# A change to a kernel

A Trainium2 kernel in raw Bass. Each change is traced through the code before it is run; then its result is given, and at the end why.

## The inputs

From the reference program:

~~~python
D_MODEL = 2048
BATCH = 1
SEQ = 256
DEPTH = 2
DEC_BATCH = 8
DEC_SEQ = 8
PAST_LEN = 2048
PAGE_SIZE = 128
N_MIXERS = 2
N_ATTN_LAYERS = (DEPTH + 1) // 2
N_POOL_LAYERS = DEPTH // 2
N_HEADS = 8
HEAD_DIM = D_MODEL // N_HEADS // 2
V_DIM = 2 * HEAD_DIM
N_META = 16
POOL_WINDOWS = (2, 4, 8, 16)
N_POOL_GROUPS = len(POOL_WINDOWS)
POOL_GROUP_DIM = D_MODEL // N_POOL_GROUPS
POOL_STATE = max(POOL_WINDOWS) - 1
D_FF = ((8 * D_MODEL + 3 * 256 - 1) // (3 * 256)) * 256
Q_BLOCK = 128
RMS_EPS = 1e-6
SUBLN_EPS = 1e-5
NEG_INF = -1e30
kernel_name = "hybrid_diffattn_pool_decoder_step"
_drawn_inputs = setup_inputs
def setup_inputs(seed: int = 0) -> dict:
    key = jax.random.key(seed)
    ks = jax.random.split(key, 24)
    n_pages = PAST_LEN // PAGE_SIZE
    n_pool_pages = (DEC_BATCH * n_pages * 5 + 3) // 4
    f32 = jnp.float32
    nrm = lambda k, s, sc: jax.random.normal(k, s, f32) * sc
    page_table = jax.random.permutation(ks[5], n_pool_pages)[:DEC_BATCH * n_pages]
    page_table = page_table.reshape(DEC_BATCH, n_pages).astype(jnp.int32)
    return {
        "x_prompt": nrm(ks[0], (BATCH, SEQ, D_MODEL), 1.0),
        "x_sample": nrm(ks[1], (DEC_BATCH, DEC_SEQ, D_MODEL), 1.0),
        "cache_k": nrm(ks[2], (N_ATTN_LAYERS, n_pool_pages, PAGE_SIZE, 2 * N_HEADS, HEAD_DIM), 1.0),
        "cache_v": nrm(ks[3], (N_ATTN_LAYERS, n_pool_pages, PAGE_SIZE, N_HEADS, V_DIM), 1.0),
        "state_pool": nrm(ks[4], (N_POOL_LAYERS, DEC_BATCH, POOL_STATE, D_MODEL), 1.0),
        "page_table": page_table,
        "meta_tokens": nrm(ks[6], (N_META, D_MODEL), 1.0),
        "mix_norm": 1.0 + nrm(ks[7], (DEPTH, D_MODEL), 0.1),
        "ffn_norm": 1.0 + nrm(ks[8], (DEPTH, D_MODEL), 0.1),
        "final_norm": 1.0 + nrm(ks[9], (D_MODEL,), 0.1),
        "w_qkv": nrm(ks[10], (N_ATTN_LAYERS, D_MODEL, 3 * D_MODEL), D_MODEL ** -0.5),
        "lambda_q1": nrm(ks[11], (N_ATTN_LAYERS, HEAD_DIM), 0.1),
        "lambda_k1": nrm(ks[12], (N_ATTN_LAYERS, HEAD_DIM), 0.1),
        "lambda_q2": nrm(ks[13], (N_ATTN_LAYERS, HEAD_DIM), 0.1),
        "lambda_k2": nrm(ks[14], (N_ATTN_LAYERS, HEAD_DIM), 0.1),
        "subln_gain": 1.0 + nrm(ks[15], (N_ATTN_LAYERS, V_DIM), 0.1),
        "w_o": nrm(ks[16], (N_ATTN_LAYERS, D_MODEL, D_MODEL), D_MODEL ** -0.5),
        "w_pool": nrm(ks[17], (N_POOL_LAYERS, N_POOL_GROUPS, POOL_GROUP_DIM, POOL_GROUP_DIM), POOL_GROUP_DIM ** -0.5),
        "pool_scale": 1.0 + nrm(ks[18], (N_POOL_LAYERS, D_MODEL), 0.1),
        "w_gate_up": nrm(ks[19], (DEPTH, D_MODEL, 2 * D_FF), D_MODEL ** -0.5),
        "w_down": nrm(ks[20], (DEPTH, D_FF, D_MODEL), D_FF ** -0.5),
    }
def setup_inputs(seed=0):
    import zlib
    import numpy as np
    out = dict(_drawn_inputs(seed))
    spreads = {}
    factors = {'lambda_q2': 64.0, 'lambda_k2': 27.384}
    for name, (base, spread) in spreads.items():
        noise = np.random.default_rng([zlib.crc32(name.encode()), seed]).standard_normal(out[name].shape)
        drawn = base * np.exp(spread * noise) if base else spread * noise
        out[name] = __import__('jax').numpy.asarray(drawn.astype(out[name].dtype))
    for name, factor in factors.items():
        out[name] = (out[name] * factor).astype(out[name].dtype)
    return out
~~~

## The kernel

This version passes the check below. Parts that the changes do not touch are left out, as marked.

~~~python
from contextlib import ExitStack
import numpy as np
import concourse.bass as bass
from concourse import mybir
F32 = mybir.dt.float32
F32R = mybir.dt.float32r
I32 = mybir.dt.int32
ALU = mybir.AluOpType
ACT = mybir.ActivationFunctionType
AX = mybir.AxisListType
P = 128
D = 2048
# ... lines 13 to 33 left out
BLOCKS = FC // 4
U_K = 0
U_Q = U_K + 16
U_V = U_Q + 16
# ... lines 38 to 153 left out
def trunk(nc, x_prompt, x_sample, cache_k, cache_v, state_pool, page_table, meta_tokens, mix_norm, ffn_norm,
# ... lines 155 to 159 left out
    with ctx:
# ... lines 161 to 306 left out
        kflat = cache_k.rearrange("a n k j d -> (a n k) (j d)")
        vflat = cache_v.rearrange("a n k h e -> (a n k) (h e)")
        wqkv = w_qkv.rearrange("a k n -> (a k) n")
        wo = w_o.rearrange("a k n -> (a k) n")
        block = ctx.enter_context(nc.Block())
        AHEAD = {0: U_K + 1}
        NORM_GAIN = {1: "ffn0", 2: "mix1", 3: "ffn1", 4: "final"}
        GROUPS = ((0, 8), (8, 12), (12, 16))
        def squares_n(k, c):
            return len(GROUPS) + DC * (k - 1) + c + 1
        def sums_n(k, c):
            return len(GROUPS) + (DC - 1) * (k - 1) + c
        def gain_of(k, c):
            return gains[:, GK[NORM_GAIN[k]] + c:GK[NORM_GAIN[k]] + c + 1]
        def norm_n(k, c):
            return DC * (k // 2 if k % 2 == 0 else (k + 1) // 2) + c + 1
        def chunk_done(k, c):
            if k == 2 or k == 4:
                b = 4 + c % 4
                return bank_free[b], bank_n("f0" if k == 2 else "f1", b, 4 * (BLOCKS - 1) + c // 4) + 1
            if k == 3:
                b = c % 8
                return bank_free[b], bank_n("pg", b, c // 8) + 1
            b = c % 4
            return bank_free[b], bank_n({0: "in", 1: "wo"}[k], b, c // 4) + 1
        def y_set(n):
            quad, tile = n // 3, n % 3
            return y_tm[0:(128, 128, TS)[tile], tile, 512 * quad:512 * quad + 512]
        def y_rows(n):
            quad, tile = n // 3, n % 3
            yp = y_prompt.rearrange("b t d -> (b t) d")
            ys = y_sample.rearrange("b t d -> (b t) d")
            return (yp[0:128], yp[128:256], ys)[tile][:, 512 * quad:512 * quad + 512]
        def hi_turn(n, i=0, step=0):
            _, turn = nth(n, SPLIT, i, step)
            return turn + 1
        def tile_of(n):
            h, k = divmod(n, 3)
            qt = 2 - k
            return h, qt, (P, P, TAIL)[qt], (P, 2 * P, TP)[qt], qt + 1
        def tile_at(t, phase):
            n, at = divmod(t - PA0, PHASES)
            return n if at == phase and 0 <= n < TILES else None
        def nth(n, ring, i=0, step=0):
            return n % ring, n // ring + (step // ring) * i
        def bank_n(phase, bank, k, full=False):
            return before(phase, bank, full) + k + 1
        @block.sync
        def _(sp):
            def load(src, n, i=0, step=0, dst=None):
                slot, turn = nth(n, RAW, i, step)
                if n >= RAW:
                    half_slot, half_turn = nth(n - RAW, SPLIT, i, step)
                    sp.wait_ge(split_ready[half_slot], half_turn + 1)
                out = raw[slot][:, :] if dst is None else dst(raw[slot])
                sp.dma_start(out, src).then_inc(raw_full[slot], 16)
            def cols256(w, row, col):
                return w[row:row + 1024, bass.ds(col, 256)].rearrange("(c p) n -> p c n", p=P)
            def as8(r):
                return r[:, :].rearrange("p (c n) -> p c n", c=8)
            def as4(r):
                return r[:, :].rearrange("p (c n) -> p c n", c=4)
            def wide(w, base, col0, peel):
                if peel:
# ... lines 371 to 377 stand in the diff
            sp.wait_ge(rows_in, 80)
            wide(wqkv, U_K, D, True)
            wide(wqkv, U_Q, 0, False)
            wide(wqkv, U_V, 2 * D, False)
            sp.wait_ge(ids_in, 16)
            def page(flat, at):
                n = sp.value_load(page_ids[0:1, at:at + 1], min_val=0, max_val=NPOOLED - 1)
                return flat[bass.ds(n * PAGE, PAGE), :]
            def page_used(n):
                kind, at = PAGE_ORDER[n]
                if kind == "k":
                    sp.wait_ge(kt_full, 4 * at + 4)
                else:
                    sp.wait_ge(v_done, at + 1)
            for n, (kind, at) in enumerate(PAGE_ORDER):
                slot = n % SLOTS
                if n < RAW:
                    half_slot, half_turn = nth(U_V + 12 + n, SPLIT)
                    sp.wait_ge(split_ready[half_slot], half_turn + 1)
                elif n < SLOTS:
                    for half_slot in range(SPLIT):
                        sp.wait_ge(unit_used[half_slot], U_WO // SPLIT + 1)
                else:
                    page_used(n - SLOTS)
                src = page(kflat, at) if kind == "k" else page(vflat, NPAGE * (at // PER) + at % PER)
                sp.dma_start(pages[slot][:, :], src).then_inc(page_full[slot], 16)
# ... lines 404 to 410 stand in the diff
                gu = w_gate_up.rearrange("a k n -> (a k) n")
                dn = w_down.rearrange("a k n -> (a k) n")
                def pair(n, f0, i, step):
                    for j in range(4):
                        col = f0 + (F if j >= 2 else 0)
                        load(cols256(gu, layer * D + 1024 * (j % 2), col), n + j, i, step, dst=as8)
                def down(n, row, i, step):
                    for d in range(4):
                        src = dn[bass.ds(layer * F + row, 512), 512 * d:512 * d + 512]
                        load(src.rearrange("(c p) n -> p c n", p=P), n + d, i, step, dst=as4)
                pair(base, 0, 0, 0)
                pair(base + 4, 256, 0, 0)
                for i in range((BLOCKS - 1) // 2):
                    for b in range(2):
                        n = base + 8 + 12 * b
                        f0 = 1024 * i + 512 * (b + 1)
                        pair(n, f0, i, 24)
                        down(n + 4, 1024 * i + 512 * b, i, 24)
                        pair(n + 8, f0 + 256, i, 24)
                down(base + 12 * BLOCKS - 4, 512 * (BLOCKS - 1), 0, 0)
            ffn(0, U_F0)
            wp = w_pool.rearrange("a g k n -> (a g k) n")
            for g in range(4):
                load(wp[512 * g:512 * g + 512, :].rearrange("(c p) n -> p c n", p=P), U_PG + g, dst=as4)
            ffn(1, U_F1)
            for n in range(1, 12, 2):
                b = OUT_BANKS[n]
                sp.wait_ge(bank_free[b], bank_n("out", b, OUT_BANKS[:n].count(b)) + 1)
                sp.dma_start(y_rows(n), y_set(n)).then_inc(y_stored, 16)
            sp.wait_ge(y_stored, 16 * 12)
        @block.gpsimd
        def _(pool):
            pool.dma_start(io_tm[0:META, 0, :], meta_tokens).then_inc(rows_in, 16)
            xp = x_prompt.rearrange("b t d -> (b t) d")
            xs = x_sample.rearrange("b t d -> (b t) d")
            pool.dma_start(io_tm[META:P, 0, :], xp[0:P - META, :]).then_inc(rows_in, 16)
            pool.dma_start(io_tm[:, 1, :], xp[P - META:2 * P - META, :]).then_inc(rows_in, 16)
            pool.dma_start(io_tm[0:TAIL, 2, :], xp[2 * P - META:SEQ, :]).then_inc(rows_in, 16)
            pool.dma_start(io_tm[TAIL:ROWS[2], 2, :], xs).then_inc(rows_in, 16)
            def pow_half(out, src, expo):
                return pool.tensor_tensor(out, src, expo, ALU.pow)
            def store_tm(src, prompt, sample, done):
                pool.dma_start(prompt[0:128, :], src[:, 0, :]).then_inc(done, 16)
                pool.dma_start(prompt[128:256, :], src[:, 1, :]).then_inc(done, 16)
                pool.dma_start(prompt[256:TP, :], src[0:TAIL, 2, :]).then_inc(done, 16)
                pool.dma_start(sample, src[TAIL:ROWS[2], 2, :]).then_inc(done, 16)
            def ahead(k):
                n = AHEAD[k]
                r, t = n % RAW, n % SPLIT
                pool.wait_ge(hi_ready[t], hi_turn(n))
                pool.tensor_tensor(wlo[t][:, :], raw[r][:, :], whi[t][:, :].bitcast(F32), ALU.subtract)\
                    .then_inc(split_ready[t], 1)
            ahead(0)
            for b in range(6):
                pool.wait_ge(bank_free[b], bank_n("kg", b, 3) + 1)
            store_tm(kv_tm, new_k_prompt.rearrange("a b t j d -> (a b t) (j d)"),
                     new_k_sample.rearrange("a b t j d -> (a b t) (j d)"), k_stored)
            for b in range(6):
                pool.wait_ge(bank_free[b], bank_n("vg", b, 3) + 1)
            store_tm(kv_tm, new_v_prompt.rearrange("a b t h e -> (a b t) (h e)"),
                     new_v_sample.rearrange("a b t h e -> (a b t) (h e)"), stored)
            for t in range(STEPS + 2):
                n = tile_at(t, 4)
                if n is not None:
                    pool.wait_ge(pa_ms, n + 1)
# ... lines 476 to 522 left out
            row_rates(4)
            pool.wait_ge(k_stored, 64)
        @block.scalar
        def _(act):
            act.dma_start(cst[:, :], consts).then_inc(consts_in, 16)
            for n, src in enumerate((mix_norm[0, :], ffn_norm[0, :], mix_norm[1, :], ffn_norm[1, :], final_norm,
                                     pool_scale[0, :])):
                act.dma_start(gain_rows[16 * n:16 * n + 16, :], src.rearrange("(c p) -> c p", p=P))\
                    .then_inc(gains_in, 16)
            for n, src in enumerate((lambda_q1, lambda_k1, lambda_q2, lambda_k2)):
                act.dma_start(lam_rows[:, n, :], src).then_inc(lams_in, 16)
            act.dma_start(stage[0][0:1, :], subln_gain[:, 0:P]).then_inc(lams_in, 16)
            act.dma_start(stage[1][0:1, :], subln_gain[:, P:VD]).then_inc(lams_in, 16)
            def split_hi(n, i=0, step=0):
                r, kr = nth(n, RAW, i, step)
                t, kt = nth(n, SPLIT, i, step)
                act.wait_ge(raw_full[r], 16 * (kr + 1))
                act.wait_ge(unit_used[t], kt + 1)
                act.activation(whi[t][:, :], raw[r][:, :], ACT.Copy).then_inc(hi_ready[t], 1)
            split_hi(0)
            act.wait_ge(lam_step, 4)
            act.activation(lsc[0:1, 2:4], lsc[0:1, 0:2], ACT.Exp).then_inc(lam_exp, 1)
            def square(g):
                a, b = GROUPS[g]
                for c in range(max(a, b - 4), b):
                    act.wait_ge(*chunk_done(0, c))
                act.activation(xf[:, a:b, :], hT[:, a:b, :], ACT.Square).then_inc(squares, 1)
            for c in range(DC):
                b = c % 4
                act.wait_ge(bank_full[b], bank_n("in", b, c // 4, True))
                act.activation(hT[:, c, :], ps[b][:, 0:T], ACT.Copy).then_inc(bank_free[b], 1)
                for g, (_, end) in enumerate(GROUPS):
                    if end == c + 1:
                        square(g)
            split_hi(AHEAD[0])
            act.wait_ge(bank_free[7], bank_n("n0", 7, 0) + 1)
            act.activation(rms[:, 1, :], rms[:, 0, :], ACT.Sqrt).then_inc(rms_ready, 1)
            for c in range(DC):
                act.wait_ge(norm_f, c + 1)
                act.activation(xhi[:, c, :], xf[:, c, :], ACT.Copy).then_inc(norm_hi, 1)
            def roots(k, phase, c0):
                act.wait_ge(bank_free[7], bank_n(phase, 7, 0) + 1)
                act.activation(r_of[k][:, c0:T], mean_sq[:, c0:T], ACT.Sqrt).then_inc(rms_ready, 1)
            def chunk(k, c, c0):
                act.wait_ge(*chunk_done(k, c))
                if k % 2:
                    act.activation((yhi if k == 1 else xhi)[:, c, c0:T], hT[:, c, c0:T], ACT.Copy,
                                   scale=gain_of(k, c)).then_inc(norm_hi, 1)
                if c >= 3:
                    act.wait_ge(sums, sums_n(k, c - 2))
                act.activation((sq[c % 2] if c else acc)[:, c0:T], hT[:, c, c0:T], ACT.Square).then_inc(squares, 1)
            def turned_rows(n):
                quad, tile = n // 3, n % 3
                b, r = n % 4, ROWS[tile]
                act.wait_ge(bank_full[b], bank_n("ut", b, n // 4, True))
                act.activation(y_tm[0:r, tile, 512 * quad:512 * quad + 512], ps[b][0:r, :], ACT.Copy)\
                    .then_inc(bank_free[b], 1)
            for base in (U_K, U_Q, U_V):
                if base == U_Q:
                    for j in range(SUBS):
                        b = 6 + j % 2
                        act.wait_ge(bank_full[b], bank_n("kt", b, j // 2, True))
                        act.activation(kT[:, j, :], ps[b][:, 0:T], ACT.Copy).then_inc(bank_free[b], 1)
                first, rounds = (1 if base == U_K else 0), (3 if base == U_V else 4)
# ... lines 587 to 593 stand in the diff
                    for j in range(3):
                        split_hi(base + 12 + j + 1)
            def keys_out(t, g):
                act.wait_ge(kt_full, 4 * t + g + 1)
                if t >= 2:
                    act.wait_ge(s_full, PER * ((t - 2) // NPAGE) + (t - 2) % NPAGE + 1)
                act.activation(keyT[t % 2][:, 512 * g:512 * g + 512], ps[g % 2][:, :], ACT.Copy)\
                    .then_inc(kt_act, 1)
            def probs_out(u, turned):
                kk = PAGE if u % PER < NPAGE else ROWS[2]
                act.wait_ge(pt_full, turned)
                if u >= 4:
                    act.wait_ge(v_done, u - 3)
                src = ps[3][0:kk, 64 * (u % 4):64 * (u % 4) + 64].rearrange("p (h q) -> p h q", h=H)
                act.activation(aT[u % 4][0:kk, :, 0:NT], src, ACT.Copy).then_inc(pt_out, 1)
            def exps(i):
                act.wait_ge(smax, i + 1)
                act.activation(sc[i % 2][:, :], sc[i % 2][:, :], ACT.Exp, bias=nmx[i % 2], accum_out=lsum[i % 2])\
                    .then_inc(sexp, 1)
            def out_squares(i):
                act.wait_ge(v_done, PER * (i + 1))
                if i >= 2:
                    act.wait_ge(o_turned, i - 1)
                for e in range(2):
                    act.activation(o_seq[i % 2][:, VD * e:VD * e + VD], ps[4 + i % 2][:, VD * e:VD * e + VD], ACT.Square,
                                   accum_out=oss[i % 2][:, e:e + 1]).then_inc(o_ss, 1)
            def out_features(i):
                act.wait_ge(o_turned, i + 1)
                for e in range(2):
                    src = ps[4 + i % 2][:, 2 * P * e:2 * P * e + 2 * P].rearrange("p (f m x) -> p m f x", f=2, x=32)
                    act.activation(feature_cols(slice(TP + NT * i, TP + NT * i + NT))[:, e, :, :, :],
                                   src[:, :, :, 0:NT], ACT.Copy).then_inc(o_out, 1)
            def tile_exps(n):
                _, _, r, ke, _ = tile_of(n)
                act.wait_ge(pa_max, n + 1)
                for j in range(2):
                    act.activation(pa_s[0:r, j, 0:ke], pa_s[0:r, j, 0:ke], ACT.Exp, bias=pnm[0:r, j:j + 1],
                                   accum_out=pl[0:r, j:j + 1]).then_inc(pa_exp, 1)
            def tile_turned(n):
                _, _, r, _, nk = tile_of(n)
                act.wait_ge(pa_turned, n + 1)
                for k in range(nk):
                    kk = (P, P, TAIL)[k]
                    act.activation(pa_t[0:kk, k, 0:r], ps[6][0:kk, P * k:P * k + r], ACT.Copy).then_inc(pa_taken, 1)
            def tile_squares(n):
                _, _, r, _, _ = tile_of(n)
                act.wait_ge(pa_out, n + 1)
                act.activation(pa_o[0:r, :], ps[7][0:r, 0:VD], ACT.Square, accum_out=pss[0:r, :])\
                    .then_inc(pa_ss, 1)
            def tile_features(n):
                h, qt, r, _, _ = tile_of(n)
                act.wait_ge(pa_back, n + 1)
                act.activation(qT[:, 2 * h:2 * h + 2, P * qt:P * qt + r],
                               ps[6][:, 0:2 * P].rearrange("p (f x) -> p f x", f=2)[:, :, 0:r], ACT.Copy)\
                    .then_inc(pa_done, 1)
            act.wait_ge(cleared, 5)
            for t in range(-1, STEPS + 2):
                if tile_at(t, 3) is not None:
                    tile_turned(tile_at(t, 3))
                if tile_at(t, 4) is not None:
                    tile_squares(tile_at(t, 4))
                if tile_at(t - PHASES, 0) is not None:
                    tile_features(tile_at(t - PHASES, 0))
                if t + 1 < PAGES:
# ... lines 658 to 685 left out
            def ffn(k, phase, base, c0):
                def pair(n, i, step, order, buf, first=False):
                    if first:
# ... lines 689 to 700 left out
                pair(base, 0, 0, 0, hA_hi[0], first=True)
# ... lines 702 to 757 left out
        def _(dve):
# ... lines 759 to 770 left out
                dve.tensor_tensor(lam_rows[:, 2 * n, :], lam_rows[:, 2 * n, :], lam_rows[:, 2 * n + 1, :], ALU.mult)\
                    .then_inc(lam_step, 1)
            for n in range(2):
                dve.wait_ge(lam_step, n + 1)
                dve.tensor_reduce(lsc[0:1, n:n + 1], lam_rows[:, 2 * n, :], AX.X, ALU.add).then_inc(lam_step, 1)
            dve.wait_ge(lam_exp, 1)
            dve.tensor_scalar(lsc[0:1, 4:5], lsc[0:1, 2:3], lsc[0:1, 3:4], LAM0, ALU.subtract, ALU.add)\
                .then_inc(lam_ready, 1)
            dve.wait_ge(bank_full[4], 1)
            dve.tensor_scalar(gains[:, :], ps[4][:, 0:96], 1.0, None, ALU.mult).then_inc(bank_free[4], 1)
            dve.wait_ge(bank_full[5], 1)
            dve.tensor_scalar(subln[:, :], ps[5][:, 0:VD], 1.0 - LAM0, None, ALU.mult).then_inc(bank_free[5], 1)
            dve.wait_ge(bank_full[6], 1)
            dve.tensor_scalar(nlam, ps[6][:, 0:1], -1.0, None, ALU.mult).then_inc(gains_ready, 1)
            dve.tensor_scalar(lam_b, ps[6][:, 0:1], 1.0, None, ALU.mult).then_inc(bank_free[6], 1)
            split_lo(0)
            for g, (a, b) in enumerate(GROUPS):
                dve.wait_ge(squares, g + 1)
                dve.tensor_reduce(parts0[:, g, :], xf[:, a:b, :].rearrange("p c t -> p t c"), AX.X, ALU.add)\
                    .then_inc(sums, 1)
            def rates(phase, m, y, tmp, c0, done):
                dve.wait_ge(bank_full[7], bank_n(phase, 7, 0, True))
                dve.tensor_scalar(m, ps[7][:, 0:T - c0], 1.0 / D, 1e-6, ALU.mult, ALU.add).then_inc(bank_free[7], 1)
                dve.wait_ge(rms_ready, done + 1)
                dve.reciprocal(y, y).then_inc(rms_step, 1)
                dve.wait_ge(rms_step, 4 * done + 1)
                dve.tensor_tensor(tmp, y, y, ALU.mult).then_inc(rms_step, 1)
                dve.wait_ge(rms_step, 4 * done + 2)
                dve.scalar_tensor_tensor(out=tmp, in0=tmp, scalar=-0.5, in1=m, op0=ALU.mult, op1=ALU.mult)\
                    .then_inc(rms_step, 1)
                dve.wait_ge(rms_step, 4 * done + 3)
                dve.scalar_tensor_tensor(out=y, in0=tmp, scalar=1.5, in1=y, op0=ALU.add, op1=ALU.mult)\
                    .then_inc(rms_step, 1)
                dve.wait_ge(rms_step, 4 * done + 4)
            rates("n0", rms[:, 0, :], rms[:, 1, :], newton[:, :], 0, 0)
            for c in range(DC + 1):
                if c < DC:
                    dve.scalar_tensor_tensor(out=xf[:, c, :], in0=hT[:, c, :],
                                             scalar=gains[:, GK["mix0"] + c:GK["mix0"] + c + 1],
                                             in1=rms[:, 1, :], op0=ALU.mult, op1=ALU.mult).then_inc(norm_f, 1)
                if c > 0:
                    dve.wait_ge(norm_hi, c)
                    dve.tensor_tensor(xlo[:, c - 1, :], xf[:, c - 1, :], xhi[:, c - 1, :].bitcast(F32),
                                      ALU.subtract).then_inc(norm_ready, 1)
            def chunk(k, c, c0):
                if k % 2:
                    dve.wait_ge(norm_hi, norm_n(k, c))
                    hi, lo = (yhi, ylo) if k == 1 else (xhi, xlo)
                    dve.scalar_tensor_tensor(out=lo[:, c, c0:T], in0=hT[:, c, c0:T], scalar=gain_of(k, c),
                                             in1=hi[:, c, c0:T].bitcast(F32), op0=ALU.mult, op1=ALU.subtract)\
                        .then_inc(norm_ready, 1)
                elif c:
                    dve.wait_ge(squares, squares_n(k, c))
                    if c > 1:
                        dve.wait_ge(sums, sums_n(k, c - 1))
                    dve.tensor_tensor(acc[:, c0:T], acc[:, c0:T], sq[c % 2][:, c0:T], ALU.add).then_inc(sums, 1)
            def row_means(k):
                dve.wait_ge(bank_full[7], bank_n(f"n{k}", 7, 0, True))
                dve.tensor_scalar(row_ms, ps[7][:, 0:3], 1.0 / D, 1e-6, ALU.mult, ALU.add).then_inc(bank_free[7], 1)
            def turned_rows(n):
                quad, tile = n // 3, n % 3
                b, r = n % 4, ROWS[tile]
                dve.wait_ge(bank_full[b], bank_n("ut", b, n // 4, True))
                dve.tensor_scalar(y_tm[0:r, tile, 512 * quad:512 * quad + 512], ps[b][0:r, :], 1.0, None, ALU.mult)\
# ... lines 835 to 841 stand in the diff
                if j % 2 == 0:
                    return
                t, kt = nth(base + j, SPLIT, i, 4)
                for tile in range(3):
                    b = 3 * (j // 2) + tile
                    dve.wait_ge(unit_used[t], kt + 2)
                    dve.tensor_scalar(kv_tm[0:ROWS[tile], tile, bass.ds(512 * i + 256 * (j // 2), 256)],
                                      ps[b][0:ROWS[tile], 0:256], 1.0, None, ALU.mult).then_inc(bank_free[b], 1)
            def tm_phase(base, last):
# ... lines 851 to 857 stand in the diff
                        if j < 3:
                            split_lo(base + 12 + j + 1)
                        if j % 2:
                            t, kt = nth(base + 12 + j, SPLIT)
                            for tile in range(3):
                                b = 3 * (j // 2) + tile
                                dve.wait_ge(unit_used[t], kt + 2)
                                at = 1536 + 256 * (j // 2)
                                dve.tensor_scalar(kv_tm[0:ROWS[tile], tile, at:at + 256],
# ... lines 867 to 873 stand in the diff
                    t, kt = nth(U_Q + j, SPLIT, i, 4)
                    for e in range(2):
                        b = 2 * (j // 2) + e
                        dve.wait_ge(unit_used[t], kt + 2)
                        dve.tensor_scalar(qT[:, 4 * i + 2 * (j // 2) + e, :], ps[b][:, 0:T],
                                          float(DH) ** -0.5, None, ALU.mult).then_inc(bank_free[b], 1)
                split_round(U_Q, i, q_evac)
            dve.wait_ge(k_stored, 64)
            tm_phase(U_V, True)
            for a in aT:
                dve.memset(a[:, :, :], 0.0).then_inc(cleared, 1)
            dve.memset(pa_n[:, :], 0.0).then_inc(cleared, 1)
            for a in qp:
                dve.memset(a[:, :], 0.0).then_inc(padded, 1)
            dve.tensor_scalar(crow0, sel[:, 1:2], lam_b, None, ALU.mult).then_inc(sign_step, 1)
            dve.wait_ge(sign_step, 1)
            dve.tensor_tensor(rowsign, crow0, sel[:, 0:1], ALU.add).then_inc(sign_step, 1)
            dve.wait_ge(padded, 2)
            def queries(i):
                if i >= 2:
                    dve.wait_ge(s_full, PER * (i - 1))
                src = qT[:, :, TP + NT * i:TP + NT * i + NT].rearrange("p (a m) x -> p a m x", m=4)
                dve.tensor_scalar(qp_of(i % 2), src, 1.0, None, ALU.mult).then_inc(qp_set, 1)
            def keys_out(t, g):
                dve.wait_ge(kt_full, 4 * t + g + 1)
                if t >= 2:
                    dve.wait_ge(s_full, PER * ((t - 2) // NPAGE) + (t - 2) % NPAGE + 1)
                dve.tensor_scalar(keyT[t % 2][:, 512 * g:512 * g + 512], ps[g % 2][:, :], 1.0, None, ALU.mult)\
                    .then_inc(kt_dve, 1)
            def scores_out(u):
                i, m = divmod(u, PER)
                dve.wait_ge(s_full, u + 1)
                if i >= 2:
                    dve.wait_ge(pt_full, u - 2 * PER + 1)
                if m < NPAGE:
                    dve.scalar_tensor_tensor(out=sc[i % 2][:, PAGE * m:PAGE * m + PAGE], in0=alibi,
                                             scalar=pagestep[:, m:m + 1], in1=ps[2][:, 0:PAGE],
                                             op0=ALU.add, op1=ALU.add).then_inc(s_out, 1)
                else:
                    dve.tensor_tensor(sc[i % 2][:, PAST:KEYS], newbias[:, i, :], ps[2][:, 0:ROWS[2]], ALU.add)\
                        .then_inc(s_out, 1)
            def maxima(i):
                dve.wait_ge(s_out, PER * (i + 1))
                dve.tensor_reduce(mx[i % 2], sc[i % 2][:, :], AX.X, ALU.max).then_inc(smax_step, 1)
                dve.wait_ge(smax_step, i + 1)
                dve.tensor_scalar(nmx[i % 2], mx[i % 2], -1.0, None, ALU.mult).then_inc(smax, 1)
            def factors(i):
                dve.wait_ge(sexp, i + 1)
                dve.reciprocal(rl[i % 2], lsum[i % 2]).then_inc(comb_step, 1)
                dve.wait_ge(sign_step, 2)
                dve.wait_ge(comb_step, 2 * i + 1)
                dve.tensor_tensor(crow[i % 2], rl[i % 2], rowsign, ALU.mult).then_inc(comb_step, 1)
                dve.wait_ge(comb_step, 2 * i + 2)
                if i >= 2:
                    dve.wait_ge(pt_full, PER * (i - 1))
                dve.tensor_scalar(combs[i % 2][:, :], comb, crow[i % 2], None, ALU.mult).then_inc(comb_set, 1)
            def out_means(i):
                dve.wait_ge(o_ss, 2 * i + 2)
                dve.tensor_scalar(oms[i % 2], oss[i % 2], 1.0 / VD, 1e-5, ALU.mult, ALU.add).then_inc(o_ms, 1)
            def out_normed(i):
                dve.wait_ge(o_rs, i + 1)
                if i >= 2:
                    dve.wait_ge(o_turned, i - 1)
                for e in range(2):
# ... lines 938 to 1024 left out
            def ffn(k, phase, base, c0):
                w = T - c0
                r = r_of[2 * k + 1]
                def pair(n, i, step, order, hi, lo, first=False):
                    if first:
# ... lines 1030 to 1054 left out
                def down(n, i, step, order):
                    for d in range(4):
                        last = order == BLOCKS - 1
                        if last and k == 0 and d > 1:
# ... lines 1059 to 1064 left out
                        for e in range(4):
# ... lines 1066 to 1071 left out
                            if last and 4 * d + e > 0:
# ... lines 1073 to 1075 left out
                pair(base, 0, 0, 0, hA_hi[0], hA_lo[0], first=True)
# ... lines 1077 to 1127 left out
        @block.tensor
        def _(pe):
            for s in unit_used:
                pe.sem_inc(s, 1)
            for s in bank_free:
                pe.sem_inc(s, 1)
            def take(phase, b, k, more=0):
                pe.wait_ge(bank_free[b], bank_n(phase, b, k) + more)
            pe.wait_ge(consts_in, 16)
            pe.wait_ge(rows_in, 80)
            for c in range(DC):
                b = c % 4
                take("in", b, c // 4)
                for t in range(3):
                    r = ROWS[t]
                    mm = pe.transpose(ps[b][:, P * t:P * t + r], io_tm[0:r, t, P * c:P * c + P], ident[0:r, 0:r])
                mm.then_inc(bank_full[b], 1)
            pe.wait_ge(gains_in, 96)
            take("in", 4, 0)
            pe.transpose(ps[4][:, 0:96], gain_rows[:, :], ident[0:96, 0:96]).then_inc(bank_full[4], 1)
            pe.wait_ge(ones_set, 2)
            pe.wait_ge(lams_in, 96)
            take("in", 5, 0)
            for e in range(2):
                mm = pe.matmul(ps[5][:, P * e:P * e + P], ones[0:1, :], stage[e][0:1, :], start=True, stop=True)
            mm.then_inc(bank_full[5], 1)
            pe.wait_ge(lam_ready, 1)
            take("in", 6, 0)
            pe.matmul(ps[6][:, 0:1], ones[0:1, :], lsc[0:1, 4:5], start=True, stop=True).then_inc(bank_full[6], 1)
            def mean(k, c0):
                take(f"n{k}", 7, 0)
                pe.wait_ge(sums, sums_n(k, DC - 1))
                pe.matmul(ps[7][:, 0:T - c0], ones[:, :], acc[:, c0:T], start=True, stop=True)\
                    .then_inc(bank_full[7], 1)
            def row_means(k, tiles):
                take(f"n{k}", 7, 0)
                pe.wait_ge(sums, sums_n(k, DC - 1))
                for tile, (at, r) in enumerate(tiles):
                    mm = pe.matmul(ps[7][0:r, tile:tile + 1], acc[:, at:at + r], ones[:, 0:1], start=True, stop=True)
                mm.then_inc(bank_full[7], 1)
            def three(out, w_hi, w_lo, a_hi, a_lo, first, last, swap=False):
                if swap:
                    ops = ((a_hi, w_hi), (a_lo, w_hi), (a_hi, w_lo))
                else:
                    ops = ((w_hi, a_hi), (w_hi, a_lo), (w_lo, a_hi))
                for n, (l, r) in enumerate(ops):
                    mm = pe.matmul(out, l, r, start=first and n == 0, stop=last and n == 2)
                return mm
            def w8(t, c):
                return (whi[t][:, 256 * c:256 * c + 256], wlo[t][:, 256 * c:256 * c + 256])
            def unit_ready(n, i=0, step=0):
                t, kt = nth(n, SPLIT, i, step)
                pe.wait_ge(split_ready[t], kt + 1)
                return t
            def fm_block(n, i, step, banks, ready, c0, x=(xhi, xlo), between=None):
                for half_ in range(2):
                    t = unit_ready(n + half_, i, step)
                    for c in range(8):
                        cc = 8 * half_ + c
                        ready(cc)
                        hi, lo = w8(t, c)
                        for e in range(2):
                            mm = three(ps[banks[e]][:, 0:T - c0], hi[:, P * e:P * e + P], lo[:, P * e:P * e + P],
                                       x[0][:, cc, c0:T], x[1][:, cc, c0:T], cc == 0, cc == 15)
                    mm.then_inc(unit_used[t], 1)
# ... lines 1193 to 1199 stand in the diff
                        for half_ in range(2):
                            t = unit_ready(base + 2 * blk + half_, i, 4)
                            for c in range(8):
                                cc = 8 * half_ + c
                                pe.wait_ge(norm_ready, cc + 1)
                                hi, lo = w8(t, c)
                                for tile in range(3):
                                    r = ROWS[tile]
                                    mm = three(ps[3 * blk + tile][0:r, 0:256], hi, lo,
                                               xhi[:, cc, P * tile:P * tile + r], xlo[:, cc, P * tile:P * tile + r],
# ... lines 1210 to 1216 stand in the diff
                        fm_block(base + 2 * blk, i, 4, (2 * blk, 2 * blk + 1), ready, 0)
            take("n0", 7, 0)
            for g in range(len(GROUPS)):
                pe.wait_ge(sums, g + 1)
                mm = pe.matmul(ps[7][:, 0:T], ones[:, :], parts0[:, g, :], start=(g == 0), stop=(g == len(GROUPS) - 1))
            mm.then_inc(bank_full[7], 1)
            tm_phase(U_K, "kg")
            for b in range(6):
                pe.wait_ge(bank_free[b], bank_n("kg", b, 3) + 1)
            for j in range(SUBS):
                b = 6 + j % 2
                take("kt", b, j // 2)
                for t in range(3):
                    r = ROWS[t]
                    mm = pe.transpose(ps[b][:, P * t:P * t + r], kv_tm[0:r, t, P * j:P * j + P], ident[0:r, 0:r])
                mm.then_inc(bank_full[b], 1)
            fm_phase(U_Q, "qg", lambda cc: None)
            tm_phase(U_V, "vg")
            for b in range(4):
                pe.wait_ge(bank_free[b], bank_n("qg", b, 3) + 1)
            def page_in(kind, at):
                n = PAGE_LOAD[kind, at]
                pe.wait_ge(page_full[n % SLOTS], 16 * (n // SLOTS + 1))
                return pages[n % SLOTS]
            def turn_keys(t, half_):
                src = page_in("k", t)
                for g in (2 * half_, 2 * half_ + 1):
                    pe.wait_ge(kt_dve if g % 2 else kt_act, 2 * t + half_)
                    for e in range(4):
                        c = 4 * g + e
                        mm = pe.transpose(ps[g % 2][:, P * e:P * e + P], src[:, P * c:P * c + P], ident)
                    mm.then_inc(kt_full, 1)
            def scores(u):
                i, m = divmod(u, PER)
                t = NPAGE * i + m
                if m < NPAGE:
                    pe.wait_ge(kt_act, 2 * t + 2)
                    pe.wait_ge(kt_dve, 2 * t + 2)
                if m == 0:
                    pe.wait_ge(qp_set, i + 1)
                pe.wait_ge(s_out, u)
                for j in range(SUBS):
                    a, b = divmod(j, 4)
                    keys = keyT[t % 2][:, P * j:P * j + P] if m < NPAGE else kT[:, j, 256:T]
                    n = PAGE if m < NPAGE else ROWS[2]
                    at = 128 * a + 32 * b
                    mm = pe.matmul(ps[2][32 * b:32 * b + 32, 0:n], qp[i % 2][:, at:at + 32], keys, start=(a == 0), stop=(a == 3), skip_group_check=True)
                mm.then_inc(s_full, 1)
            def turn_probs(u, taken):
                i, m = divmod(u, PER)
                kk = PAGE if m < NPAGE else ROWS[2]
                pe.wait_ge(comb_set, i + 1)
                pe.wait_ge(pt_out, taken)
                pe.matmul(ps[3][0:kk, 64 * (u % 4):64 * (u % 4) + 64], sc[i % 2][:, PAGE * m:PAGE * m + kk],
                          combs[i % 2][:, :], start=True, stop=True, skip_group_check=True).then_inc(pt_full, 1)
            def values(u):
                i, m = divmod(u, PER)
                pe.wait_ge(pt_out, u + 1)
                if m == 0 and i >= 2:
                    pe.wait_ge(o_out, 2 * (i - 1))
                src, kk = (page_in("v", u), PAGE) if m < NPAGE else (kv_tm[:, 2, :], ROWS[2])
                for h in range(H):
                    a, b = divmod(h, 4)
                    mm = pe.matmul(ps[4 + i % 2][32 * b:32 * b + 32, VD * a:VD * a + VD], aT[u % 4][0:kk, h, :],
                                   src[0:kk, VD * h:VD * h + VD], start=(m == 0 and a == 0), stop=(m == NPAGE),
                                   skip_group_check=True)
                mm.then_inc(v_done, 1)
# ... lines 1284 to 1321 left out
            for t in range(-1, STEPS + 2):
# ... lines 1323 to 1337 left out
                for u in values_at(t):
                    values(u)
# ... lines 1340 to 1346 left out
            def ffn(k, phase, base, c0, after):
# ... lines 1348 to 1351 left out
                def pair(n, i, step, order, first=False):
                    for blk in range(2):
                        for e in range(2):
                            take(phase, 2 * blk + e, 0, order)
                        fm_block(n + 2 * blk, i, step, (2 * blk, 2 * blk + 1), ready, c0, x,
                                 (lambda: mean(2 * k + 1, c0)) if first and blk == 0 else None)
# ... lines 1358 to 1387 left out
                pair(base, 0, 0, 0, first=True)
# ... lines 1389 to 1451 left out
def kernel(**inputs):
# ... lines 1453 to 1459 left out
    data["consts"] = _np.concatenate(list(constants().values()), axis=1).astype(_np.float32)
# ... lines 1461 to 1470 left out
~~~

## The check

Each version is built for the chip and then run in the instruction-level simulator with its race detector on. The run must end, and the outputs must be finite and agree with the reference within bounds. A version can fail by a data race, a semaphore race, a deadlock, NaN or inf, wrong values, a read of memory that it has not written, or a refusal by the build. The simulator fills memory that was never written with NaN and refuses most reads of bytes that still belong to an earlier tile.

## Change 1, to the kernel above

~~~diff
--- before.py
+++ after.py
@@ -371,7 +371,7 @@
                     for j in range(4):
                         load(cols256(w, 1024 * (j % 2), col0 + 256 * (j // 2)), base + j, dst=as8)
                     base, col0 = base + 4, col0 + 512
-                with sp.Fori(0, 3 if peel else 4) as i:
+                for i in range(0, 3 if peel else 4):
                     for j in range(4):
                         load(cols256(w, 1024 * (j % 2), col0 + 512 * i + 256 * (j // 2)), base + j, i, 4, dst=as8)
             sp.dma_start(page_ids[:, :], page_table.rearrange("(a b) c -> a (b c)", a=1)).then_inc(ids_in, 16)
@@ -404,7 +404,7 @@
             for j in range(RAW):
                 page_used(max(n for n in range(len(PAGE_ORDER)) if n % SLOTS == j))
                 load(cols256(wo, 1024 * (j % 2), 256 * (j // 2)), U_WO + j, dst=as8)
-            with sp.Fori(0, 3) as i:
+            for i in range(0, 3):
                 for j in range(4):
                     load(cols256(wo, 1024 * (j % 2), 512 + 512 * i + 256 * (j // 2)), U_WO + 4 + j, i, 4, dst=as8)
             def ffn(layer, base):
@@ -587,7 +587,7 @@
                 if base == U_K:
                     for j in range(1, 4):
                         split_hi(base + j + 1)
-                with act.Fori(first, rounds) as i:
+                for i in range(first, rounds):
                     for j in range(4):
                         split_hi(base + j + 1, i, 4)
                 if base == U_V:
@@ -835,7 +835,7 @@
                     .then_inc(bank_free[b], 1)
             def split_round(base, i, evac):
                 for j in range(4):
-                    if not (isinstance(i, int) and base + j + 1 in AHEAD.values()):
+                    if not (i == 0 and base + j + 1 in AHEAD.values()):
                         split_lo(base + j + 1, i, 4)
                     evac(j)
             def tm_evac(base, i, j):
@@ -851,7 +851,7 @@
                 first = 1 if base == U_K else 0
                 if first:
                     split_round(base, 0, lambda j: tm_evac(base, 0, j))
-                with dve.Fori(first, 3 if last else 4) as i:
+                for i in range(first, 3 if last else 4):
                     split_round(base, i, lambda j: tm_evac(base, i, j))
                 if last:
                     for j in range(4):
@@ -867,7 +867,7 @@
                                                   ps[b][0:ROWS[tile], 0:256], 1.0, None, ALU.mult)\
                                     .then_inc(bank_free[b], 1)
             tm_phase(U_K, False)
-            with dve.Fori(0, 4) as i:
+            for i in range(0, 4):
                 def q_evac(j):
                     if j % 2 == 0:
                         return
@@ -1193,7 +1193,7 @@
                     if between is not None and half_ == 0:
                         between()
             def tm_phase(base, phase):
-                with pe.Fori(0, 4) as i:
+                for i in range(0, 4):
                     for blk in range(2):
                         for tile in range(3):
                             take(phase, 3 * blk + tile, 0, i)
@@ -1210,7 +1210,7 @@
                                                cc == 0, cc == 15, swap=True)
                             mm.then_inc(unit_used[t], 1)
             def fm_phase(base, phase, ready):
-                with pe.Fori(0, 4) as i:
+                for i in range(0, 4):
                     for blk in range(2):
                         for e in range(2):
                             take(phase, 2 * blk + e, 0, i)
~~~

### Trace

1. The hunks in order.
- SP, `wide`: the loop over the q, k and v weight columns becomes a Python `range`. It touches `raw`, `raw_full`, `split_ready` and column offsets of `w_qkv`.
- SP, the `wo` loads: the same, for units from `U_WO + 4`.
- ACT: `act.Fori(first, rounds)` becomes `range`. It touches `whi`, `hi_ready`, `raw_full` and `unit_used`.
- DVE, `split_round`: the test `isinstance(i, int)` becomes `i == 0`. It decides which units DVE splits into `wlo`, and so who increments `split_ready`.
- DVE, `tm_phase`: `Fori` becomes `range`. It touches `kv_tm`, banks 0 to 5, and `bank_free`.
- DVE, the q loop: the same, with `qT` and banks 0 to 3.
- PE, `tm_phase` and `fm_phase`: the same, with `take(..., i)`, `unit_used` and banks.

2. SP trips. For K (peel) the first four loads use units `base + j` = 0 to 3. Then `base, col0 = base + 4, col0 + 512`, and the loop runs i = 0, 1, 2. With `nth(n, RAW, i, step)` giving slot `n % ring` and turn `n // ring + (step // ring) * i`, trip 0 is units 4 to 7, trip 1 units 8 to 11, trip 2 units 12 to 15. For Q, base 16, i = 0..3 gives units 16 to 31; V gives 32 to 47. The column at K's last trip, j = 2, is `D + 512 + 1024 + 256` = 3840, and its 256 columns end at 4096, the end of K. V ends at 4096 + 1536 + 256 + 256 = 6144, the width of `w_qkv`. For wo the last is 512 + 1024 + 256 = 1792, ending at 2048. All are in bounds.

3. Can the guard `if n >= RAW` change meaning? It tests the base number n, which was already a Python number; only i changes type. The RAW constant lies in left-out lines, but the test sees the same n on every trip, so the same waits are issued with evaluated turns. A load into a raw slot still follows `sp.wait_ge(split_ready[half_slot], half_turn + 1)`, and that count comes after both readers of the raw slot (ACT for `whi`, DVE or Pool for `wlo`). The Trainium skill says two DMAs sharing one semaphore in flight may mix their counts. Here the slot's next load waits for the earlier unit's split, which needed its `raw_full`. That suspicion closes.

4. Is a constant address legal for these loads? `bass.ds(col, 256)` with a Python `col` is already used by the peeled loads through the same `cols256`. The DMA has the same shape: 128 partitions, 8 runs of 1 KiB each, 1024 runs spread over 16 engines, far below the skill's 65,535 descriptors per engine.

5. ACT units. Unit 0 is split by `split_hi(0)`, and unit 1 by `split_hi(AHEAD[0])`, since `AHEAD = {0: U_K + 1}` and U_K = 0. For K, `for j in range(1, 4)` gives units 2, 3, 4. The loop with first = 1, rounds = 4 gives `j + 1 + 4 * i`: 5 to 8, 9 to 12, 13 to 16. For Q, 17 to 32. For V, rounds = 3: 33 to 44, then `base + 12 + j + 1` = 45, 46, 47. Each of 0 to 47 appears once and in order.

6. DVE units, the deliberate hunk. Would keeping the old test have skipped real units? With unrolled i every i is an int, so `isinstance` would have skipped `split_lo(1, i, 4)` for i = 1, 2, 3, that is units 5, 9 and 13. The new test: `AHEAD.values()` holds only 1. At base 0, i = 0, j = 0 the number is 1, so it is skipped; Pool's `ahead(0)` does unit 1. At i = 1, j = 0 `i == 0` is false, so unit 5 is split. At Q, i = 0, the numbers are 17 to 20, none equal to 1; at V 33 to 36, none. So DVE produces 0, then 2 to 16, 17 to 32, 33 to 44, and in the last block 45 to 47. That matches ACT's list minus Pool's unit 1.

7. Could another caller pass a loop register into `i == 0`? Every `Fori` in the printed q, k, v part is converted. Lines 938 to 1024 are left out, so a wo caller there cannot be read. If it passes Python numbers, base `U_WO` is not 0, and `base + j + 1` is not 1, so the split is made. How a register would compare is not shown and is not used in the verdict.

8. Does `split_ready` now race between Pool and DVE? The slot of unit 1 gets its first increment from Pool. DVE's next increment of that slot belongs to a unit SPLIT later and needs ACT's `hi_ready` for it, which needs `unit_used[t]` at its next value, which PE gives only after consuming unit 1 and thus after `split_ready` showed Pool's increment. The order is forced, and the counts are those of trip 0 before.

9. PE trips. `take(phase, b, 0, i)` waits `bank_n(phase, b, 0) + i`. At i = 0 the bank must be free of earlier uses, at i = 1 DVE must have done the evacuation of trip 0, and at i = 3 that of trip 2. DVE's evacuation of the block waits `unit_used[t]` at `kt + 2`: the semaphores start at 1 through `pe.sem_inc(s, 1)`, and `kt` is the unit's zero-based turn, so `kt + 2` is PE's release after this unit. PE increments on the last matmul of the unit, and the skill states matmuls complete in program order. No PSUM bank is read while written.

10. DVE addresses and closures. `tm_evac` writes `kv_tm` columns `512 * i + 256 * (j // 2)`; for K i runs 0 (peeled) to 3, ending 1536 + 256 + 256 = 2048. For V the loop covers 0 to 2 and the tail writes from 1536. In the q loop `4 * i + 2 * (j // 2) + e` at i = 3, j = 3, e = 1 is 15, within 16 chunks. The lambda `lambda j: tm_evac(base, i, j)` and `q_evac` read i late, but `split_round` calls them inside the same trip, so i is current. An integer index on the middle axis of `qT` gives `[:, T]`, as `kT[:, j, :]` does.

11. Does a name i now leak? The new assignments in the ACT, SP and DVE bodies give a local i, but the printed nested helpers (`split_hi`, `exps`, `queries`, `maxima`) take i as a parameter or unpack their own, and `pair` and `down` take it too. No printed reader picks up the leaked one.

12. Did a loop edge order anything that nothing else orders? Across trips, `wlo[t]` is rewritten by DVE after ACT's `hi_ready`, itself after `unit_used[t]`, so PE's reads are finished. `kv_tm` writes of K trips hit disjoint columns. The V overwrite follows `dve.wait_ge(k_stored, 64)` for the stores, and `unit_used` of a V unit, which PE gives after the kt transposes in its queue. The printed edges are all semaphore counts, so removed branches take no needed order away.

13. Weighing: the unrolled trips issue the same units, addresses and counts, and the one place where i's type mattered was converted to a value test. The riskiest new access is DVE's write of `wlo` for unit 5 at i = 1, j = 0, which closes on `i == 0 and base + j + 1 in AHEAD.values()`. What remains open is only a left-out caller of `split_round`. The forecast is a pass.

Verdict before the run: it passes the check (chance of passing: 94 in 100).

### Result

The version passed the check. It also gave the right result on a Trainium2 chip.

## Why change 1 passed

A near version deadlocked:

~~~text
DeadlockException: Deadlock detected!
simulate(): machine quiescent with 18 timeline(s) still parked — deadlock:
  core 0 I-13483: parked on SemWait { wait: SyncWait { sync_type: semaphore, id: 107, ant_name: Some("split_ready1"), wait_mode: sem_ge_imm, wait_value: Some(3), wait_reg: None }, receive_overhead_ns: 12 }
  core 0 I-139: parked on SemWait { wait: SyncWait { sync_type: semaphore, id: 107, ant_name: Some("split_ready1"), wait_mode: sem_ge_imm, wait_value: Some(3), wait_reg: None }, receive_overhead_ns: 0 }
[cut]
~~~

From that version to this one:

~~~diff
--- before.py
+++ after.py
@@ -836,5 +836,5 @@
             def split_round(base, i, evac):
                 for j in range(4):
-                    if not (isinstance(i, int) and base + j + 1 in AHEAD.values()):
+                    if not (i == 0 and base + j + 1 in AHEAD.values()):
                         split_lo(base + j + 1, i, 4)
                     evac(j)
~~~

The place most easily broken is who splits each weight unit. Pool's `ahead(0)` makes the `wlo` half of unit 1 only, so DVE must skip unit 1 and no other. In the printed calls of the earlier kernel `isinstance(i, int)` was true only for the literal 0 of the peeled trip `split_round(base, 0, ...)`; on later trips `i` came from `dve.Fori` and the test was false. Unrolling makes every `i` an int, and `base + j + 1` does not contain `i`.

With the old test, K trips i = 1, 2, 3 at j = 0 would therefore skip `split_lo` for units 5, 9 and 13, which nobody else splits. The new line, `i == 0 and base + j + 1 in AHEAD.values()`, is true only for base 0, i = 0, j = 0.

The near version shows this: two instructions wait for `split_ready1` to reach 3. The constant SPLIT is not printed, but a ring of 2 fits: slot 1 gets units 1, 3, 5, and the third increment, unit 5's, never comes. Likely waiters are PE's `unit_ready` and SP's `load`; the message names no engine. The rule, from the code, is that each unit needs exactly one increment of `split_ready`.

The other edits keep the same units, addresses and counts.

The trace in hindsight. The forecast was right. Step 6 decided it: it listed units 5, 9 and 13 as those the old test would drop and showed that the new test drops only unit 1. Recounted, the unit lists, the columns 3840 and 6144, and chunk 15 all hold. Step 3 left the raw ring size open and step 7 left a possible caller in left-out lines; step 12 relies on `split_lo`, whose body is not printed. The passing run settles those doubts for the simulator, and the correct chip result separately covers the run there. The near version confirms that a missing unit 5 stalls its consumers, on `split_ready1` at 3.

To carry over. When a register loop is unrolled into a Python loop, check every helper that tests the index's type: a test that told the peeled trip from the loop trips becomes true on all trips, and increments it guards can vanish.
